# A change to a kernel

A Trainium2 kernel in raw Bass. Each change is traced through the code before it is run; then its result is given, and at the end why.

## The inputs

From the reference program:

~~~python
D_MODEL = 1024
BATCH = 1
SEQ = 256
DEPTH = 2
CTX_LEN = 256
GRID_W = 64
N_DIR = 2
N_BRANCH = 3
BRANCH_WIDTH = 512
RMS_EPS = 1e-6
NEG_INF = -1e30
RWKV_HEAD = 64
RWKV_HEADS = BRANCH_WIDTH // RWKV_HEAD
RWKV_DECAY_LORA = 64
RWKV_A_LORA = 64
RWKV_V_LORA = 32
RWKV_G_LORA = 128
RWKV_LNX_EPS = 64e-5
NA_HEAD = 64
NA_HEADS = BRANCH_WIDTH // NA_HEAD
NA_WIN_R = 8
NA_WIN_C = 16
NA_QC = 16
NA_BAND = NA_QC + NA_WIN_C
NA_NCB = GRID_W // NA_QC
MLSTM_HEADS = 4
MLSTM_DQK = 64
MLSTM_DV = BRANCH_WIDTH // MLSTM_HEADS
MLSTM_CHUNK = 64
GATE_CAP = 15.0
ROPE_ROT = MLSTM_DQK // 4
ROPE_BASE = 10000.0
N_EXPERTS = 64
TOP_K = 8
N_GROUPS = 8
TOPK_GROUPS = 4
D_EXPERT = 128
D_SHARED = 256
ROUTED_SCALE = 2.5
RWKV_COLS = 3 * BRANCH_WIDTH + N_DIR * RWKV_DECAY_LORA + N_DIR * RWKV_A_LORA + RWKV_G_LORA
NA_COLS = 3 * BRANCH_WIDTH
MLSTM_QK = MLSTM_HEADS * MLSTM_DQK
MLSTM_COLS = 2 * MLSTM_QK + 2 * BRANCH_WIDTH + 2 * N_DIR * MLSTM_HEADS
GATE_COLS = N_BRANCH * D_MODEL
~~~

The reference program's inputs, by name, type and shape:

~~~text
x: float32 [1, 256, 1024]
c: float32 [1, 1024]
ctx: float32 [1, 256, 1024]
c_ctx: float32 [1024]
w_ada: float32 [2, 1024, 6144]
b_ada: float32 [2, 6144]
norm1_g: float32 [2, 1024]
norm2_g: float32 [2, 1024]
w_in: float32 [2, 1024, 8080]
rw_mu: float32 [2, 1920]
rw_w0: float32 [2, 2, 512]
rw_w2: float32 [2, 2, 64, 512]
rw_a0: float32 [2, 2, 512]
rw_a2: float32 [2, 2, 64, 512]
rw_k_k: float32 [2, 512]
rw_k_a: float32 [2, 512]
rw_r_k: float32 [2, 8, 64]
rw_g2: float32 [2, 128, 512]
rw_lnx_g: float32 [2, 512]
rw_lnx_b: float32 [2, 512]
rw_v0: float32 [1, 512]
rw_v1: float32 [1, 512, 32]
rw_v2: float32 [1, 32, 512]
na_qn_g: float32 [2, 64]
na_kn_g: float32 [2, 64]
na_rpb: float32 [2, 8, 15, 31]
ml_i_bias: float32 [2, 2, 4]
ml_f_bias: float32 [2, 2, 4]
ml_norm_g: float32 [2, 512]
w_branch: float32 [2, 3, 512, 1024]
w_out: float32 [2, 1024, 1024]
moe_router: float32 [2, 1024, 64]
moe_bias: float32 [2, 64]
moe_w_gate: float32 [2, 64, 1024, 128]
moe_w_up: float32 [2, 64, 1024, 128]
moe_w_down: float32 [2, 64, 128, 1024]
sh_w_gate: float32 [2, 1024, 256]
sh_w_up: float32 [2, 1024, 256]
sh_w_down: float32 [2, 256, 1024]
~~~

## The kernel

This version passes the check below. Parts that the changes do not touch are left out, as marked.

~~~python
from contextlib import ExitStack
import numpy as np
import concourse.bass as bass
from concourse import mybir
F32 = mybir.dt.float32
U32 = mybir.dt.uint32
ALU = mybir.AluOpType
ACT = mybir.ActivationFunctionType
AX = mybir.AxisListType
P = 128
D = 1024
KD = D // P
SEQ = 256
CTX = 256
T = CTX + SEQ
# ... lines 16 to 18 left out
GRID_W = 64
HD = 64
HEADS = C // HD
# ... lines 22 to 32 left out
SLOTS = 128
# ... lines 34 to 36 left out
RING = 8
# ... lines 38 to 49 left out
    at = 0
# ... lines 51 to 59 left out
    at = 0
# ... lines 61 to 69 left out
def constants():
    c = np.zeros((P, NCST), np.float32)
    def put(name, a):
        at, n = CST[name]
# ... lines 74 to 106 left out
    row = np.arange(P)[:, None]
# ... lines 108 to 117 left out
class Signal:
    def __init__(self, sem, base=0):
        self.sem = sem
        self.base = base
    def at(self, n):
        return self.base + n
    def advance(self, n):
        self.base += n
class Kit:
    def __init__(self, nc):
        self.nc, self.free, self.used, self.count = nc, [], [], 0
    def signals(self, *names, fresh=False):
        out = []
        for n in names:
            self.count += 1
            if fresh or not self.free:
                s = Signal(self.nc.alloc_semaphore(f"{n}_{self.count}"))
            else:
                s = self.free.pop(0)
            if not fresh:
                self.used.append(s)
            out.append(s)
        return out
    def end_stage(self):
        self.free += self.used
        self.used = []
    def cst(self, name, rows=P):
        at, n = CST[name]
        return self.cst_sb[0:rows, at:at + n]
    def par(self, l, name, rows=P):
        at, n = PAR[name]
        return self.par_sb[0:rows, l * NPAR + at:l * NPAR + at + n]
ADA_FIRST = 4
ADA_BLOCKS = [(l, b) for l in range(DEPTH) for b in range(12)][ADA_FIRST:]
def finish_modulation(dve, k, l, b, s, psT, turned_view):
    dve.tensor_tensor(k.mod[:, l, s, b * 4:(b + 1) * 4], turned_view, k.par(l, "bada")[:, b * 4:(b + 1) * 4], ALU.add)
def scale_modulation(dve, k, l, b):
    at, g = {2: (1, "n1"), 3: (1, "n1"), 8: (4, "n2"), 9: (4, "n2")}[b]
    for s in range(2):
        last = dve.scalar_tensor_tensor(
# ... lines 158 to 223 stand in the diff
        tmp = ctx.enter_context(nc.sbuf_tensor(f"norm_tmp{l}{which}", [P, KD, T], F32))
# ... lines 225 to 244 stand in the diff
                act.activation(rstd[:, t0:T], ps[:, 0:N], ACT.Sqrt, scale=1.0 / D, bias=k.cst("eps")[:, 0:1]
                               ).then_inc(root_done.sem, 1)
                for c in range(KD):
                    act.wait_ge(scaled.sem, scaled.at(c + 1))
                    for s in range(2):
                        if s * CTX >= t0:
                            last = act.activation(h[:, c, s * CTX:(s + 1) * CTX], tmp[:, c, s * CTX:(s + 1) * CTX],
                                                  ACT.Identity,
                                                  scale=k.mod[:, l, s, scale * KD + c:scale * KD + c + 1],
                                                  bias=k.mod[:, l, s, shift * KD + c:shift * KD + c + 1])
                    last.then_inc(h_done.sem, 1)
            @block.vector
            def _(dve):
                dve.wait_ge(root_done.sem, root_done.at(1))
                dve.reciprocal(rstd[:, t0:T], rstd[:, t0:T])
                dve.drain()
                for c in range(KD):
                    dve.tensor_tensor(tmp[:, c, t0:T], x[:, c, t0:T], rstd[:, t0:T], ALU.mult).then_inc(scaled.sem, 1)
            @block.tensor
            def _(pe):
                for c in range(KD):
                    pe.wait_ge(sq_done.sem, sq_done.at(c + 1))
                    last = pe.matmul(ps[:, 0:N], k.cst("ones"), tmp[:, c, t0:T], start=c == 0, stop=c == KD - 1)
# ... lines 268 to 275 stand in the diff
    NBLK, NB = 10, 6
    ada = ADA_BLOCKS if l == 0 else []
    NA = len(ada)
# ... lines 279 to 290 stand in the diff
        if NA:
            aring = ctx.enter_context(nc.sbuf_tensor("ada_ring2", [P, 3, KD, 512], F32))
            row = ctx.enter_context(nc.sbuf_tensor("mod_row2", [P, 2, P], F32))
# ... lines 294 to 317 stand in the diff
                sp.wait_ge(h_saved.sem, h_saved.at(16))
            @block.tensor
            def _(pe):
                def modulate(a):
                    if a == 0:
                        pe.wait_ge(zeroed.sem, zeroed.at(1))
                    pe.wait_ge(ada_in[a % 3].sem, ada_in[a % 3].at(a // 3 * 16 + 16))
                    if a:
                        pe.wait_ge(ada_out.sem, ada_out.at(a))
                    for c in range(KD):
                        for g in range(4):
                            last = pe.matmul(psA[32 * g:32 * g + 2, 0:P], k.silu[:, c],
                                             aring[:, a % 3, c, g * P:(g + 1) * P], start=c == 0, stop=c == KD - 1)
                    last.then_inc(ada_done.sem, 1)
                def turn(a):
                    pe.wait_ge(ada_out.sem, ada_out.at(a + 1))
                    if a:
                        pe.wait_ge(ada_mod.sem, ada_mod.at(a))
                    pe.transpose(psT[:, 0:P], row[:, a % 2], k.cst("ident")).then_inc(ada_turned.sem, 1)
                for j in range(NBLK):
                    pe.wait_ge(win_in[j % 2].sem, win_in[j % 2].at(j // 2 * 16 + 16))
                    for m in range(4):
                        n = 4 * j + m
                        if n >= NB:
                            pe.wait_ge(tile_out.sem, tile_out.at(n - NB + 1))
                        for c in range(KD):
                            if j < 8:
                                last = pe.matmul(ps[:, n % NB, first(n):T], ring[:, j % 2, c, m * P:(m + 1) * P],
                                                 h[:, c, first(n):T], start=c == 0, stop=c == KD - 1)
                            else:
                                last = pe.matmul(ps[:, n % NB], h[:, c, m * P:(m + 1) * P], ring[:, j % 2, c],
                                                 start=c == 0, stop=c == KD - 1)
                        last.then_inc(tile_done.sem, 1)
                        if NA and m % 2:
                            a = 2 * j + m // 2
                            if a:
                                turn(a - 1)
                            modulate(a)
                if NA:
                    turn(NA - 1)
            @block.scalar
            def _(act):
                def row_out(a):
                    act.wait_ge(ada_done.sem, ada_done.at(a + 1))
                    if a >= 2:
                        act.wait_ge(ada_turned.sem, ada_turned.at(a - 1))
                    act.activation(row[:, a % 2], psA[:, 0:P], ACT.Copy).then_inc(ada_out.sem, 1)
                for n in range(4 * NBLK):
                    act.wait_ge(tile_done.sem, tile_done.at(n + 1))
                    if n < 36:
                        dst = (pr if n < 16 else pn if n < 32 else vna)[:, n % (16 if n < 32 else 4), first(n):T]
                        act.activation(dst, ps[:, n % NB, first(n):T], ACT.Copy).then_inc(tile_out.sem, 1)
                    else:
                        act.activation(vml[:, n % 4, :, 0:P], ps[:, n % NB].rearrange("p (h v) -> p h v", h=ML_HEADS),
                                       ACT.Copy).then_inc(tile_out.sem, 1)
                    if NA and n % 2:
                        row_out(n // 2)
            @block.vector
            def _(dve):
                if l == DEPTH - 1:
                    for n in (*range(R_T, R_T + KC), GD_T):
                        dve.memset(pr[:, n, 0:CTX], 0.0)
                if NA:
                    dve.memset(psA[:], 0.0).then_inc(zeroed.sem, 1)
                for a, (ml, b) in enumerate(ada):
                    dve.wait_ge(ada_turned.sem, ada_turned.at(a + 1))
                    for s in range(2):
                        finish_modulation(dve, k, ml, b, s, psT, psT[:, s:P:32])
                    dve.drain()
# ... lines 387 to 393 stand in the diff
            s.advance(16 * len(range(j, NA, 3)))
def stage_attention(nc, k, l, pn, vna):
    qt0 = 0 if l == 0 else 2
    NP = HEADS // 2
    units = [(hp, qt) for hp in range(NP) for qt in range(qt0, 4)]
    NU = len(units)
    (bias_in, sq_done, qsq_done, ksum_ps, qsum_ps, logged, rk_done, rq_done, normed, s_ps, s_out, max_done, exp_done, t_done,
     pt_out, o_ps, o_scaled, o_turned, o_out) = k.signals(
        "na_bias_in", "na_ksq", "na_qsq", "na_ksum", "na_qsum", "na_log", "na_rk", "na_rq", "na_normed", "na_scores",
        "na_scores_out", "na_max", "na_exp", "na_turned", "na_turned_out", "na_pv", "na_pv_scaled", "na_pv_turned",
        "na_pv_out")
    def nk(v):
        return CTX if units[v][1] < 2 else T
    with ExitStack() as ctx:
        def sb(name, shape):
            return ctx.enter_context(nc.sbuf_tensor(f"na_{name}{l}", shape, F32))
        bias = sb("bias", [P, HEADS, 2, SEQ])
        ksq = sb("ksq", [P, NP, T])
        qsq = sb("qsq", [P, NP, T])
        rk = sb("rk", [P, NP, T])
# ... lines 414 to 421 left out
        psS = ctx.enter_context(nc.psum_tensor(f"na_psS{l}", [P, 4, 512], F32))
        psT = ctx.enter_context(nc.psum_tensor(f"na_psT{l}", [P, 2, 4, P], F32))
        psO = ctx.enter_context(nc.psum_tensor(f"na_psO{l}", [P, 2, 512], F32))
        psQ = psO[:, 0, 0:4 * HEADS].rearrange("p (q h) -> p q h", q=4)
        mixed = psO[:, :, 0:P].rearrange("p b (h n) -> p b h n", h=2)
        with nc.Block(no_gpsimd_drain=True) as block:
            @block.sync
            def _(sp):
                sp.dma_start(bias[:], k.d_nab[l].rearrange("p (h q n) -> p h q n", h=HEADS, q=2)
                             ).then_inc(bias_in.sem, 16)
            @block.scalar
            def _(act):
                for i in range(NP):
                    act.activation(ksq[:, i], pn[:, NK_T + i], ACT.Square).then_inc(sq_done.sem, 1)
# ... lines 436 to 442 left out
                for i in range(NP):
                    act.wait_ge(logged.sem, logged.at(i + 1))
                    act.activation(rk[:, i], rk[:, i], ACT.Exp, scale=-0.5).then_inc(rk_done.sem, 1)
                act.wait_ge(logged.sem, logged.at(NP + 1))
                act.activation(rq[:, qt0:4], rq[:, qt0:4], ACT.Exp, scale=-0.5).then_inc(rq_done.sem, 1)
                def weigh(v):
                    act.wait_ge(max_done.sem, max_done.at(v + 1))
                    for e in range(2):
                        last = act.activation(s[:, v % 3, e, 0:nk(v)], s[:, v % 3, e, 0:nk(v)], ACT.Exp,
                                              bias=neg[:, v, e:e + 1], accum_out=tot[:, v, e:e + 1])
                    last.then_inc(exp_done.sem, 1)
                def turned_out(v):
                    for e in range(2):
# ... lines 456 to 459 left out
                        act.activation(pt[:, e, 0:n], psT[:, e, 0:n], ACT.Copy).then_inc(pt_out.sem, 1)
# ... lines 461 to 474 left out
            def _(dve):
# ... lines 476 to 488 left out
                def scores_out(v):
# ... lines 490 to 493 left out
                    for e in range(2):
                        bank, scale = 2 * (v % 2) + e, rq[:, qt, 2 * hp + e:2 * hp + e + 1]
# ... lines 496 to 504 left out
                def scaled(v):
# ... lines 506 to 519 left out
            def _(pe):
                for i in range(NP):
                    pe.wait_ge(sq_done.sem, sq_done.at(i + 1))
                    pe.matmul(psS[:, i], k.cst("blk"), ksq[:, i], start=True, stop=True).then_inc(ksum_ps.sem, 1)
# ... lines 524 to 539 left out
                def turn(v):
                    pe.wait_ge(exp_done.sem, exp_done.at(v + 1))
                    for e in range(2):
                        if v:
                            pe.wait_ge(pt_out.sem, pt_out.at(2 * v - 1 + e))
                        for j in range(nk(v) // P):
                            last = pe.transpose(psT[:, e, j], s[:, v % 3, e, j * P:(j + 1) * P], k.cst("ident"))
                        last.then_inc(t_done.sem, 1)
                def mix(v):
# ... lines 549 to 578 left out
def stage_mlstm(nc, k, l, pr, pn, vml):
# ... lines 580 to 587 left out
    NG = 3 if l == 0 else 2
    c0 = q0 * P
    with ExitStack() as ctx:
        def sb(name, shape):
            return ctx.enter_context(nc.sbuf_tensor(f"ml_{name}{l}", shape, F32))
        def pp(name, shape):
            return ctx.enter_context(nc.psum_tensor(f"ml_{name}{l}", shape, F32))
# ... lines 595 to 617 left out
        psT = pp("psT", [P, 2, 512])
# ... lines 619 to 628 left out
        with nc.Block(no_gpsimd_drain=True) as block:
            @block.sync
            def _(sp):
                sp.dma_start(mc[:], k.d_mlc).then_inc(cst_in.sem, 16)
            @block.gpsimd
            def _(pool):
                for d in range(2):
                    pool.memset(w[:, d], 0.0)
                pool.memset(vml[:, :, :, P:MV], 1.0).then_inc(zeroed.sem, 1)
            @block.scalar
            def _(act):
# ... lines 640 to 655 left out
                act.wait_ge(zeroed.sem, zeroed.at(1))
# ... lines 657 to 661 left out
                for u, (h, d) in enumerate(units):
                    row = d * 4 + h
                    def diagonal(i):
                        act.wait_ge(arg_done.sem, arg_done.at(u + 1))
                        n, cols = w_at(i, i)
                        return act.activation(w[:, d, n, cols], arg[:, d, i * P:(i + 1) * P], ACT.Exp,
                                              bias=gT[:, i, row:row + 1])
                    def full(i, j):
                        n, cols = w_at(i, j)
                        return act.activation(w[:, d, n, cols], bs[:, d, j * P:(j + 1) * P], ACT.Exp,
                                              bias=gT[:, i, row:row + 1])
# ... lines 673 to 675 left out
                    act.activation(bs[:, d, c0:T], psB[:, c0:T], ACT.Copy).then_inc(bs_done.sem, 1)
# ... lines 677 to 695 left out
            def _(dve):
# ... lines 697 to 720 left out
                dve.tensor_scalar(gc[:], g[:, 0:CTX], F[:, CTX - 1:CTX], None, ALU.add).then_inc(b_done.sem, 1)
                dve.wait_ge(cst_in.sem, cst_in.at(16))
# ... lines 723 to 782 left out
            def _(pe):
# ... lines 784 to 794 left out
                pe.wait_ge(cst_in.sem, cst_in.at(16))
# ... lines 796 to 813 left out
                def mix(u):
# ... lines 815 to 844 left out
def stage_rwkv_features(nc, k, l, pr, sg, aa, kk, ka, g):
# ... lines 846 to 854 left out
    with ExitStack() as ctx:
        def sb(name, shape):
            return ctx.enter_context(nc.sbuf_tensor(f"rf_{name}{l}", shape, F32))
# ... lines 858 to 868 left out
        ps = ctx.enter_context(nc.psum_tensor(f"rf_ps{l}", [P, 4, 512], F32))
# ... lines 870 to 873 left out
        with nc.Block(no_gpsimd_drain=True) as block:
            @block.sync
            def _(sp):
                sp.dma_start(lw[:], k.d_lora[l]).then_inc(w_in.sem, 16)
                if l:
                    sp.dma_start(vf[:], k.d_vf).then_inc(vf_moved.sem, 16)
                else:
                    sp.wait_ge(shifted.sem, shifted.at(NT))
                    sp.dma_start(k.d_vf, pr[:, V_T:V_T + KC]).then_inc(vf_moved.sem, 16)
                    sp.wait_ge(vf_moved.sem, vf_moved.at(16))
            @block.scalar
            def _(act):
# ... lines 886 to 892 left out
                for n, (kind, d, c) in enumerate(jobs):
                    act.wait_ge(lora_done.sem, lora_done.at(n + 1))
                    if kind == "w":
                        last = act.activation(sg[:, d, c], ps[:, n % 4], ACT.Sigmoid,
                                              bias=k.par(l, "w0")[:, d * KC + c:d * KC + c + 1])
                    elif kind == "a":
                        last = act.activation(aa[:, d, c], ps[:, n % 4], ACT.Sigmoid,
                                              bias=k.par(l, "a0")[:, d * KC + c:d * KC + c + 1])
# ... lines 901 to 993 left out
def stage_rwkv_scan(nc, k, l, pr, pn, sg, aa, kk, ka, y):
# ... lines 995 to 998 left out
    sem = [dict(zip(names, k.signals(*[f"scan{d}_{n}" for n in names]))) for d in range(2)]
# ... lines 1000 to 1003 left out
    with ExitStack() as ctx:
        def sb(name, shape):
            return [ctx.enter_context(nc.sbuf_tensor(f"sc_{name}{l}{d}", shape, F32)) for d in range(2)]
# ... lines 1007 to 1019 left out
        at = sb("at", [P, KC, L])
        cm = [pr[:, WD_T:WD_T + 3].rearrange("p a (b c n) -> p (a b) c n", b=2, c=KC),
              ctx.enter_context(nc.sbuf_tensor(f"sc_cm{l}", [P, 6, KC, L], F32))[:]]
# ... lines 1023 to 1028 left out
        S = sb("S", [P, KC, L])
        wl = [sb(f"wl{b}", [P, KC]) for b in range(2)]
        ps = [ctx.enter_context(nc.psum_tensor(f"sc_ps{l}{d}", [P, 4, 512], F32)) for d in range(2)]
# ... lines 1032 to 1042 left out
        psS = [half(d, 2, 1) for d in range(2)]
# ... lines 1044 to 1117 left out
            def _(pool):
                for n in range(1, NST):
                    for d in range(2):
                        operands(pool, d, n)
# ... lines 1122 to 1256 left out
                                last.then_inc(sem[d]["turned"].sem, 1)
# ... lines 1258 to 1305 left out
def stage_rwkv_readout(nc, k, l, pr, aa, ka, g, y):
    (y_sum, mean_ps, cen, sq_done, var_ps, logged, root_done, both_a, bon_in, bon_ps, bon_out, scaled, affine, out_done) = \
        k.signals("ro_ysum", "ro_mean", "ro_centred", "ro_sq", "ro_var", "ro_log", "ro_root", "ro_both_a", "ro_bonus_in",
                  "ro_bonus", "ro_bonus_out", "ro_scaled", "ro_affine", "ro_out")
    t0 = 0 if l == 0 else CTX
    N = T - t0
    with ExitStack() as ctx:
        def sb(name, n):
            return ctx.enter_context(nc.sbuf_tensor(f"ro_{name}{l}", [P, n, N], F32))
# ... lines 1315 to 1318 left out
        with nc.Block(no_gpsimd_drain=True) as block:
            @block.gpsimd
            def _(pool):
                for c in range(KC):
                    pool.tensor_tensor(t1[:, c], aa[:, 0, c, t0:T], aa[:, 1, c, t0:T], ALU.add).then_inc(both_a.sem, 1)
# ... lines 1324 to 1353 left out
            def _(act):
                for c in range(KC):
                    act.wait_ge(cen.sem, cen.at(c + 1))
                    act.activation(sq[:, c], y[:, 0, c, t0:T], ACT.Square).then_inc(sq_done.sem, 1)
                for c in range(KC):
                    act.wait_ge(var_ps.sem, var_ps.at(c + 1))
                    act.activation(root[:, c], psV[:, c, 0:N], ACT.Ln, scale=1.0 / HD, bias=k.cst("eps")[:, 1:2]
                                   ).then_inc(logged.sem, 1)
                for c in range(KC):
                    act.wait_ge(logged.sem, logged.at(c + 1))
                    act.activation(root[:, c], root[:, c], ACT.Exp, scale=-0.5).then_inc(root_done.sem, 1)
                for c in range(KC):
                    act.wait_ge(scaled.sem, scaled.at(c + 1))
                    act.activation(y[:, 0, c, t0:T], y[:, 0, c, t0:T], ACT.Identity, scale=k.par(l, "lg")[:, c:c + 1],
                                   bias=k.par(l, "lb")[:, c:c + 1]).then_inc(affine.sem, 1)
            @block.tensor
            def _(pe):
                for c in range(KC):
                    pe.wait_ge(y_sum.sem, y_sum.at(c + 1))
                    if c >= 2:
                        pe.wait_ge(cen.sem, cen.at(c - 1))
                    pe.matmul(psM[:, c % 2, 0:N], k.cst("blk"), y[:, 0, c, t0:T], start=True, stop=True
                              ).then_inc(mean_ps.sem, 1)
                for c in range(KC):
                    pe.wait_ge(sq_done.sem, sq_done.at(c + 1))
                    pe.matmul(psV[:, c, 0:N], k.cst("blk"), sq[:, c], start=True, stop=True).then_inc(var_ps.sem, 1)
                for c in range(KC):
                    pe.wait_ge(bon_in.sem, bon_in.at(c + 1))
                    if c >= 2:
                        pe.wait_ge(bon_out.sem, bon_out.at(c - 1))
                    pe.matmul(psB[:, c % 2, 0:N], k.cst("blk"), bon[:, c], start=True, stop=True
                              ).then_inc(bon_ps.sem, 1)
# ... lines 1386 to 1388 left out
def stage_merge(nc, k, l, pr, pn, x, h, t0, x_source):
    N = T - t0
    (bw0, bw1, gw0, gw1, wo_in, x_in, hx_in, g_done, g_out, y_done, y_out, merged, o_done, x_done) = k.signals(
        "mg_b_in0", "mg_b_in1", "mg_g_in0", "mg_g_in1", "mg_wo_in", "mg_x_in", "mg_hx_in", "mg_gate", "mg_gate_out", "mg_y",
        "mg_y_out", "mg_merged", "mg_o", "mg_x")
    b_in, g_in = (bw0, bw1), (gw0, gw1)
    NG, NB = 3 * KD, 3 * KC
    with ExitStack() as ctx:
        ring = ctx.enter_context(nc.sbuf_tensor(f"mg_ring{l}", [P, 2, NG + NB, P], F32))
# ... lines 1398 to 1406 left out
            def _(sp):
                def load_branch(m):
                    sp.dma_start(ring[:, m % 2, NG:], k.d_mg[l, m].rearrange("p (k n) -> p k n", n=P)[:, NG:]
                                 ).then_inc(b_in[m % 2].sem, 16)
                def load_gates(m):
                    sp.dma_start(ring[:, m % 2, 0:NG], k.d_mg[l, m].rearrange("p (k n) -> p k n", n=P)[:, 0:NG]
                                 ).then_inc(g_in[m % 2].sem, 16)
                load_branch(0)
                sp.dma_start(h[:, :, t0:T], k.d_h[:, :, t0:T]).then_inc(hx_in.sem, 16)
                load_gates(0)
                load_gates(1)
                load_branch(1)
                sp.dma_start(wo[:], k.d_wo[l]).then_inc(wo_in.sem, 16)
                sp.dma_start(x[:, :, t0:T], x_source[:, :, t0:T]).then_inc(x_in.sem, 16)
                for m in range(2, KD):
                    sp.wait_ge(g_done.sem, g_done.at(3 * (m - 1)))
                    load_gates(m)
                    sp.wait_ge(y_done.sem, y_done.at(3 * (m - 1)))
                    load_branch(m)
# ... lines 1426 to 1462 left out
            def _(act):
                for m in range(KD):
                    if m:
                        act.wait_ge(merged.sem, merged.at(m))
                    for b in range(3):
                        act.wait_ge(g_done.sem, g_done.at(3 * m + b + 1))
                        act.activation(gate[:, b, 0:N], psG[:, b, 0:N], ACT.Sigmoid).then_inc(g_out.sem, 1)
# ... lines 1470 to 1501 left out
def stage_moe(nc, k, l, x, t0, gj, ring, h):
    N = T - t0
    NTT = N // P
    NE, GS = E_ROUTED, E_ROUTED // GROUPS
# ... lines 1506 to 1520 left out
    with ExitStack() as ctx:
        def sb(name, shape, dt=F32):
            return ctx.enter_context(nc.sbuf_tensor(f"rt_{name}{l}", shape, dt))
# ... lines 1524 to 1574 left out
        psT = ctx.enter_context(nc.psum_tensor(f"xp_psT{l}", [P, 2, KD, SLOTS], F32))
        psG = ctx.enter_context(nc.psum_tensor(f"xp_psG{l}", [P, 2, 512], F32))
        psY = ctx.enter_context(nc.psum_tensor(f"xp_psY{l}", [P, 2, 512], F32))
        bank = psT[:].rearrange("p s (q c) n -> p (s q) (c n)", q=2)
        psS = bank[:, 0, 0:NTT * NE].rearrange("p (t e) -> p t e", e=NE)
# ... lines 1580 to 1600 left out
        with nc.Block() as block:
# ... lines 1602 to 1604 left out
            def _(sp):
# ... lines 1606 to 1616 left out
                with sp.Fori(0, R) as r:
                    for u, (pair, n, e0) in enumerate(UNITS):
                        for s in range(1 + pair):
# ... lines 1620 to 1626 left out
                            which = sp.value_load(perm[0:1, at:at + 1], min_val=0, max_val=NE - 1)
# ... lines 1628 to 1631 left out
            def _(pool):
# ... lines 1633 to 1635 left out
                pool.memset(k.scratch[:, 3:4], 0.0).then_inc(out1.sem, 1)
# ... lines 1637 to 1641 left out
                def gather(r, u):
                    pool.wait_ge(turned.sem, rows_free(r, u))
# ... lines 1644 to 1672 left out
            def _(pe):
# ... lines 1674 to 1706 left out
                pe.matmul(psKey, k.cst("ones", NE), dg[:], start=True, stop=True).then_inc(key_ps.sem, 1)
# ... lines 1708 to 1734 left out
                with pe.Fori(0, R) as r:
                    def turn(u):
                        pe.wait_ge(g_in[u % AHEAD].sem, rows_in(r, u))
                        if u == 1:
                            pe.wait_ge(gj_done.sem, gj_done.at(1))
                        for c in range(KD):
                            last = pe.transpose(psT[:, u % 2, c], xg[:, u % AHEAD, c * P:(c + 1) * P], k.cst("ident"))
                        last.then_inc(turned.sem, 1)
# ... lines 1743 to 1756 left out
                    def flip(u):
# ... lines 1758 to 1760 left out
                        pe.transpose(psG[:, u % 2, 2 * P:3 * P], a[:, u % 2], k.cst("ident")).then_inc(flipped.sem, 1)
# ... lines 1762 to 1790 left out
            def _(act):
                act.wait_ge(scored.sem, scored.at(1))
                act.activation(sc[:], psS, ACT.Sigmoid).then_inc(score_out.sem, 1)
                for tt in range(NTT):
                    for q in range(2):
# ... lines 1796 to 1798 left out
                        act.activation(ht[:, tt % 2, q * 4:q * 4 + 4], psH[:, q], ACT.Copy).then_inc(ht_out.sem, 1)
# ... lines 1800 to 1804 left out
                with act.Fori(0, R) as r:
                    def tokens_out(u):
                        act.wait_ge(turned.sem, n_at(r, u) + AHEAD + 1)
# ... lines 1808 to 1816 left out
                    def rows_out(u):
                        act.wait_ge(y_done.sem, n_at(r, u) + NU + 1)
                        act.wait_ge(stored[u % OUT].sem, out_free(r, u))
                        act.activation(y[:, u % OUT, 0:512], psY[:, 0], ACT.Copy).then_inc(out0.sem, 1)
# ... lines 1821 to 1830 left out
            def _(dve):
# ... lines 1832 to 1906 left out
                dve.tensor_scalar(dg[:], k.cst("ident", NE)[:, 0:NE], key[0:NE], None, ALU.mult).then_inc(keyed.sem, 1)
# ... lines 1908 to 1984 left out
                with dve.Fori(0, R) as r:
# ... lines 1986 to 1994 left out
                    def rows_out(u):
                        dve.wait_ge(y_done.sem, n_at(r, u) + NU + 1)
                        dve.wait_ge(stored[u % OUT].sem, out_free(r, u))
                        dve.tensor_copy(y[:, u % OUT, 512:D], psY[:, 1]).then_inc(out1.sem, 1)
# ... lines 1999 to 2031 left out
def stage_combine(nc, k, l, x, t0, gj):
    N = T - t0
    NTT = N // P
    SL, PER = 4, 2
    NL = NTT * TOP_K // PER
    y_in = k.signals(*[f"cb_y{j}" for j in range(SL)])
    summed, turned, x_done, out_done = k.signals("cb_summed", "cb_turned", "cb_x", "cb_out")
    with ExitStack() as ctx:
        yg = ctx.enter_context(nc.sbuf_tensor(f"cb_yg{l}", [P, SL, PER, D], F32))
        acc = ctx.enter_context(nc.sbuf_tensor(f"cb_acc{l}", [P, 2, D], F32))
        ps = ctx.enter_context(nc.psum_tensor(f"cb_ps{l}", [P, 2, KD, P], F32))
        d_y = k.d_y.rearrange("(t p g j) n -> t g p j n", p=P, g=TOP_K // PER, j=PER)
        with nc.Block() as block:
            @block.sync
            def _(sp):
                for m in range(NL):
                    if m >= SL:
                        sp.wait_ge(summed.sem, summed.at(PER * (m - SL + 1)))
                    sp.dma_start(yg[:, m % SL], d_y[m // (NL // NTT), m % (NL // NTT)]).then_inc(y_in[m % SL].sem, 16)
                if l == DEPTH - 1:
                    sp.wait_ge(x_done.sem, x_done.at(NTT))
                    sp.dma_start(k.d_out, x[:, :, CTX:T]).then_inc(out_done.sem, 16)
                    sp.wait_ge(out_done.sem, out_done.at(16))
            @block.vector
            def _(dve):
                def residual(tt):
                    dve.wait_ge(turned.sem, turned.at(tt + 1))
# ... lines 2059 to 2065 left out
                for tt in range(NTT):
                    for j in range(TOP_K):
# ... lines 2068 to 2071 left out
                        row = yg[:, m % SL, j % PER]
# ... lines 2073 to 2084 left out
            def _(pe):
                for tt in range(NTT):
                    pe.wait_ge(summed.sem, summed.at(8 * (tt + 1)))
                    if tt >= 2:
                        pe.wait_ge(x_done.sem, x_done.at(tt - 1))
                    for c in range(KD):
                        last = pe.transpose(ps[:, tt % 2, c], acc[:, tt % 2, c * P:(c + 1) * P], k.cst("ident"))
                    last.then_inc(turned.sem, 1)
        for j in range(SL):
            y_in[j].advance(16 * NL // SL)
        for s, n in zip((summed, turned, x_done, out_done), (8 * NTT, NTT, NTT, 16 * (l == DEPTH - 1))):
            s.advance(n)
def hybrid_backbone_kernel(nc, d):
    k = Kit(nc)
    k.d_cst, k.d_par, k.d_mlc, k.d_xin, k.d_c, k.d_ada = (d[n] for n in ("cst", "par", "mlc", "xin", "c", "ada"))
    k.d_win, k.d_mg, k.d_wo, k.d_lora, k.d_nab = (d[n] for n in ("win", "mg", "wo", "lora", "nab"))
    k.d_rt, k.d_moe, k.d_out = d["rt"], d["moe"], d["out"]
    k.d_x = nc.dram_tensor("x_keep", (P, KD, T), F32).ap()
    k.d_h = nc.dram_tensor("h_keep", (P, KD, T), F32).ap()
    k.d_vf = nc.dram_tensor("v_first", (P, KC, T), F32).ap()
    k.d_ht = nc.dram_tensor("h_rows", (T, D), F32).ap()
    k.d_y = nc.dram_tensor("y_rows", (T * TOP_K, D), F32).ap()
    with ExitStack() as top:
        def keep(name, shape, dt=F32):
            return top.enter_context(nc.sbuf_tensor(name, shape, dt))
        k.cst_sb = keep("cst", [P, NCST])
        k.par_sb = keep("par", [P, DEPTH * NPAR])
# ... lines 2112 to 2119 stand in the diff
            t0 = 0 if l < DEPTH - 1 else CTX
            with ExitStack() as lay:
                pr = lay.enter_context(nc.sbuf_tensor(f"pr{l}", [P, 16, T], F32))
# ... lines 2123 to 2130 stand in the diff
                    stage_attention(nc, k, l, pn, vna)
                    k.end_stage()
                    stage_mlstm(nc, k, l, pr, pn, vml)
                    k.end_stage()
                with ExitStack() as rw:
                    def big(name, shape):
                        return rw.enter_context(nc.sbuf_tensor(f"{name}{l}", shape, F32))
                    sg = big("decay", [P, 2, KC, T])
                    aa = big("aa", [P, 2, KC, T])
                    kk = big("kkn", [P, KC, T])
                    ka = big("kka", [P, KC, T])
                    g = big("gg", [P, KC, T])
                    stage_rwkv_features(nc, k, l, pr, sg, aa, kk, ka, g)
                    k.end_stage()
                    stage_rwkv_scan(nc, k, l, pr, pn, sg, aa, kk, ka, sg)
                    k.end_stage()
                    stage_rwkv_readout(nc, k, l, pr, aa, ka, g, sg)
                    k.end_stage()
                with nc.sbuf_tensor(f"h2_{l}", [P, KD, T], F32) as h:
                    stage_merge(nc, k, l, pr, pn, x, h, t0, k.d_x if l else k.d_xin)
                    k.end_stage()
            NTT = (T - t0) // P
            with nc.sbuf_tensor(f"gj{l}", [P, NTT * 8], F32) as gj:
                with nc.sbuf_tensor(f"moe_ring{l}", [P, RING, 3 * KD, P], F32) as ring:
                    h = ring[:, RING - 4:RING - 2].rearrange("p s c n -> p (s c n)")[:, 0:KD * T].rearrange(
                        "p (c t) -> p c t", c=KD)
                    stage_norm(nc, k, l, 2, x, h, t0)
                    k.end_stage()
                    stage_moe(nc, k, l, x, t0, gj, ring, h)
                    k.end_stage()
                stage_combine(nc, k, l, x, t0, gj)
                k.end_stage()
def layout(i):
# ... lines 2164 to 2179 left out
    blocks = [r, kk, v, np.concatenate([lora, gt], -1), nq, nk_, np.concatenate([mq, mk], -1), mo, nv, mv]
# ... lines 2181 to 2207 left out
    row, col = t // GRID_W, t % GRID_W
# ... lines 2209 to 2240 left out
~~~

## The check

Each version is built for the chip and then run in the instruction-level simulator with its race detector on. The run must end, and the outputs must be finite and agree with the reference within bounds. A version can fail by a data race, a semaphore race, a deadlock, NaN or inf, wrong values, a read of memory that it has not written, or a refusal by the build. The simulator fills memory that was never written with NaN and refuses most reads of bytes that still belong to an earlier tile. The race detector takes semaphore waits and drains, with what follows from them, as order. Queue order serves between TensorE's matmuls and transposes, except in the row-tile case below; on another engine it does not order a compute instruction's write after an earlier compute instruction's read, whatever the distance. It also counts as data races, when nothing orders them, two engines on one PSUM bank and 32-partition quadrant, reads included; two matmuls from different row tiles of one tiling mode into one bank and quadrant; and two Pool instructions in which different Q7 cores both read or both write the same 16 partitions, the cores being counted from each operand's start partition. A wait on an engine's compute instruction covers its earlier compute instructions. Most reads of SBUF or PSUM bytes last written under another tensor's name are refused, padding included.

## Change 1, to the kernel above

~~~diff
--- before.py
+++ after.py
@@ -158,66 +158,112 @@
             out=k.mod[:, l, s, b * 4:(b + 1) * 4], in0=k.mod[:, l, s, b * 4:(b + 1) * 4], scalar=1.0,
             in1=k.par(l, g)[:, b * 4 - at * KD:(b + 1) * 4 - at * KD], op0=ALU.add, op1=ALU.mult)
     return last
-def stage_modulation(nc, k):
-    cst_in, silu, zeroed, block_done, row_out, turned, *ada_in = k.signals(
-        "ada_cst_in", "ada_silu", "ada_zeroed", "ada_block", "ada_row", "ada_turned",
-        *[f"ada_in{j}" for j in range(ADA_FIRST)])
+def load_projection(sp, k, l, j):
+    sp.dma_start(k.win_ring[:, j % 2], k.d_win[l, j].rearrange("p (k n) -> p k n", k=KD)
+                 ).then_inc(k.win_in[j % 2].sem, 16)
+def stage_start(nc, k, x, h, pr):
+    (cst_in, x_in0, x_in1, silu, zeroed, block_done, row_out, turned, ready, sq_done, sum_done, root_done, scaled, *ada_in) = \
+        k.signals(
+            "start_cst_in", "start_x_in0", "start_x_in1", "ada_silu", "ada_zeroed", "ada_block", "ada_row", "ada_turned",
+            "start_modulation", "start_sq", "start_sum", "start_root", "start_scaled",
+            *[f"ada_in{j}" for j in range(ADA_FIRST)])
+    x_in = (x_in0, x_in1)
     with ExitStack() as ctx:
-        ring = ctx.enter_context(nc.sbuf_tensor("ada_ring", [P, ADA_FIRST, KD, 512], F32))
+        tmp = ctx.enter_context(nc.sbuf_tensor("start_tmp", [P, KD, T], F32))
+        rstd = ctx.enter_context(nc.sbuf_tensor("start_rstd", [P, T], F32))
+        ring = ctx.enter_context(nc.sbuf_tensor("ada_ring", [P, 2, KD, 512], F32))
         cv = ctx.enter_context(nc.sbuf_tensor("cv", [P, KD, 2], F32))
         sg = ctx.enter_context(nc.sbuf_tensor("cv_sig", [P, KD, 2], F32))
-        row = ctx.enter_context(nc.sbuf_tensor("mod_row", [P, 512], F32))
-        ps = ctx.enter_context(nc.psum_tensor("mod_ps", [P, 512], F32))
-        psT = ctx.enter_context(nc.psum_tensor("modT_ps", [P, 4, P], F32))
+        row = ctx.enter_context(nc.sbuf_tensor("mod_row", [P, 2, P], F32))
+        psS = ctx.enter_context(nc.psum_tensor("start_ps", [P, 512], F32))
+        ps = ctx.enter_context(nc.psum_tensor("mod_ps", [P, 2, 512], F32))
+        psT = ctx.enter_context(nc.psum_tensor("modT_ps", [P, ADA_FIRST, 512], F32))
+        blocks = [pr[:, 0:8].rearrange("p a t -> p (a t)").rearrange("p (k n) -> p k n", k=KD),
+                  pr[:, 8:16].rearrange("p a t -> p (a t)").rearrange("p (k n) -> p k n", k=KD), ring[:, 0], ring[:, 1]]
         with nc.Block(no_gpsimd_drain=True) as block:
             @block.sync
             def _(sp):
                 sp.dma_start(cv[:], k.d_c).then_inc(cst_in.sem, 16)
-                for j in range(ADA_FIRST):
-                    sp.dma_start(ring[:, j], k.d_ada[0, j].rearrange("p (k n) -> p k n", k=KD)
-                                 ).then_inc(ada_in[j].sem, 16)
                 sp.dma_start(k.cst_sb[:], k.d_cst).then_inc(cst_in.sem, 16)
                 sp.dma_start(k.par_sb[:], k.d_par).then_inc(cst_in.sem, 16)
+                for i in range(2):
+                    sp.dma_start(x[:, 4 * i:4 * i + 4], k.d_xin[:, 4 * i:4 * i + 4]).then_inc(x_in[i].sem, 16)
+                for j in range(ADA_FIRST):
+                    sp.dma_start(blocks[j], k.d_ada[0, j].rearrange("p (k n) -> p k n", k=KD)).then_inc(ada_in[j].sem, 16)
+                load_projection(sp, k, 0, 0)
+                load_projection(sp, k, 0, 1)
             @block.scalar
             def _(act):
                 act.wait_ge(cst_in.sem, cst_in.at(48))
                 act.activation(sg[:], cv[:], ACT.Sigmoid).then_inc(silu.sem, 1)
-                act.wait_ge(block_done.sem, block_done.at(1))
-                act.activation(row[:], ps[:], ACT.Copy).then_inc(row_out.sem, 1)
+                for c in range(KD):
+                    act.wait_ge(x_in[c // 4].sem, x_in[c // 4].at(16))
+                    act.activation(tmp[:, c], x[:, c], ACT.Square).then_inc(sq_done.sem, 1)
+                act.wait_ge(sum_done.sem, sum_done.at(1))
+                act.activation(rstd[:], psS[:], ACT.Sqrt, scale=1.0 / D, bias=k.cst("eps")[:, 0:1]).then_inc(root_done.sem, 1)
+                for j in range(ADA_FIRST):
+                    act.wait_ge(block_done.sem, block_done.at(j + 1))
+                    if j >= 2:
+                        act.wait_ge(turned.sem, turned.at(j - 1))
+                    act.activation(row[:, j % 2], ps[:, j % 2, 0:P], ACT.Copy).then_inc(row_out.sem, 1)
+                act.wait_ge(scaled.sem, scaled.at(KD))
+                act.wait_ge(ready.sem, ready.at(1))
+                for c in range(KD):
+                    act.activation(h[:, c, 0:CTX], tmp[:, c, 0:CTX], ACT.Identity, scale=k.mod[:, 0, 0, KD + c:KD + c + 1],
+                                   bias=k.mod[:, 0, 0, c:c + 1])
             @block.tensor
             def _(pe):
+                pe.wait_ge(cst_in.sem, cst_in.at(48))
+                for c in range(KD):
+                    pe.wait_ge(sq_done.sem, sq_done.at(c + 1))
+                    last = pe.matmul(psS[:], k.cst("ones"), tmp[:, c], start=c == 0, stop=c == KD - 1)
+                last.then_inc(sum_done.sem, 1)
                 pe.wait_ge(silu.sem, silu.at(2))
                 pe.wait_ge(zeroed.sem, zeroed.at(1))
+                def turn(j):
+                    pe.wait_ge(row_out.sem, row_out.at(j + 1))
+                    pe.transpose(psT[:, j, 0:P], row[:, j % 2], k.cst("ident")).then_inc(turned.sem, 1)
                 for j in range(ADA_FIRST):
                     pe.wait_ge(ada_in[j].sem, ada_in[j].at(16))
-                for c in range(KD):
-                    for j in range(ADA_FIRST):
-                        last = pe.matmul(ps[32 * j:32 * j + 2], k.silu[:, c], ring[:, j, c], start=c == 0,
-                                         stop=c == KD - 1)
-                last.then_inc(block_done.sem, 1)
-                pe.wait_ge(row_out.sem, row_out.at(1))
-                for q in range(4):
-                    last = pe.transpose(psT[:, q], row[:, q * P:(q + 1) * P], k.cst("ident"))
-                last.then_inc(turned.sem, 1)
+                    if j >= 2:
+                        pe.wait_ge(row_out.sem, row_out.at(j - 1))
+                    for c in range(KD):
+                        for g in range(4):
+                            last = pe.matmul(ps[32 * g:32 * g + 2, j % 2, 0:P], k.silu[:, c],
+                                             blocks[j][:, c, g * P:(g + 1) * P], start=c == 0, stop=c == KD - 1)
+                    last.then_inc(block_done.sem, 1)
+                    turn(j)
             @block.vector
             def _(dve):
                 dve.memset(ps[:], 0.0).then_inc(zeroed.sem, 1)
                 dve.wait_ge(silu.sem, silu.at(1))
                 dve.tensor_tensor(k.silu[:], sg[:], cv[:], ALU.mult).then_inc(silu.sem, 1)
-                dve.wait_ge(turned.sem, turned.at(1))
-                for s in range(2):
-                    for b in range(ADA_FIRST):
-                        finish_modulation(dve, k, 0, b, s, psT, psT[:, :, 32 * b + s])
+                dve.wait_ge(root_done.sem, root_done.at(1))
+                dve.reciprocal(rstd[:], rstd[:])
+                dve.drain()
+                for c in range(KD):
+                    dve.tensor_tensor(tmp[:, c], x[:, c], rstd[:], ALU.mult).then_inc(scaled.sem, 1)
+                for b in range(ADA_FIRST):
+                    dve.wait_ge(turned.sem, turned.at(b + 1))
+                    for s in range(2):
+                        finish_modulation(dve, k, 0, b, s, psT, psT[:, b, s:P:32])
                 dve.drain()
                 for b in (2, 3):
                     scale_modulation(dve, k, 0, b)
-        for s, n in zip((cst_in, silu, zeroed, block_done, row_out, turned), (48, 2, 1, 1, 1, 1)):
+                dve.drain()
+                dve.memset(k.scratch[:, 0:1], 0.0).then_inc(ready.sem, 1)
+                for c in range(KD):
+                    dve.tensor_scalar(h[:, c, CTX:T], tmp[:, c, CTX:T], k.mod[:, 0, 1, KD + c:KD + c + 1],
+                                      k.mod[:, 0, 1, c:c + 1], ALU.mult, ALU.add)
+        for s, n in zip((cst_in, x_in0, x_in1, silu, zeroed, block_done, row_out, turned, ready, sq_done, sum_done, root_done,
+                         scaled),
+                        (48, 16, 16, 2, 1, ADA_FIRST, ADA_FIRST, ADA_FIRST, 1, KD, 1, 1, KD)):
             s.advance(n)
         for s in ada_in:
             s.advance(16)
-def stage_norm(nc, k, l, which, x, h, t0, x_source=None, x_home=None):
-    sq_done, sum_done, root_done, scaled, h_done, x_in, x_saved = k.signals(
-        "norm_sq", "norm_sum", "norm_root", "norm_scaled", "norm_h", "norm_x_in", "norm_x_saved")
+def stage_norm(nc, k, l, which, x, h, t0, x_home=None):
+    sq_done, sum_done, root_done, scaled, h_done, x_saved = k.signals(
+        "norm_sq", "norm_sum", "norm_root", "norm_scaled", "norm_h", "norm_x_saved")
     N = T - t0
     shift, scale = (0, 1) if which == 1 else (3, 4)
     with ExitStack() as ctx:
@@ -225,20 +271,15 @@
         rstd = ctx.enter_context(nc.sbuf_tensor(f"norm_rstd{l}{which}", [P, T], F32))
         ps = ctx.enter_context(nc.psum_tensor(f"norm_ps{l}{which}", [P, 512], F32))
         with nc.Block(no_gpsimd_drain=True) as block:
-            if x_source is not None:
-                @block.sync
-                def _(sp):
-                    for c in range(KD):
-                        sp.dma_start(x[:, c], x_source[:, c]).then_inc(x_in.sem, 16)
             if x_home is not None:
                 @block.sync
                 def _(sp):
+                    load_projection(sp, k, l, 0)
+                    load_projection(sp, k, l, 1)
                     sp.dma_start(x_home, x[:]).then_inc(x_saved.sem, 16)
                     sp.wait_ge(x_saved.sem, x_saved.at(16))
             @block.scalar
             def _(act):
-                if x_source is not None:
-                    act.wait_ge(x_in.sem, x_in.at(16 * KD))
                 for c in range(KD):
                     act.activation(tmp[:, c, t0:T], x[:, c, t0:T], ACT.Square).then_inc(sq_done.sem, 1)
                 act.wait_ge(sum_done.sem, sum_done.at(1))
@@ -268,8 +309,6 @@
                 last.then_inc(sum_done.sem, 1)
         for s, n in zip((sq_done, sum_done, root_done, scaled, h_done), (KD, 1, 1, KD, KD)):
             s.advance(n)
-        if x_source is not None:
-            x_in.advance(16 * KD)
         if x_home is not None:
             x_saved.advance(16)
 def stage_projection(nc, k, l, h, pr, pn, vna, vml):
@@ -279,12 +318,11 @@
     late = {R_T + c for c in range(KC)} | {GD_T} | {16 + t for t in (*range(NQ_T, NQ_T + 4), MQ_T, MQ_T + 1, *range(MO_T, MO_T + 4))}
     def first(n):
         return CTX if l == DEPTH - 1 and n in late else 0
-    win0, win1, tile_done, tile_out, h_saved, ada0, ada1, ada2, zeroed, ada_done, ada_out, ada_turned, ada_mod = k.signals(
-        "win_in0", "win_in1", "win_tile", "win_out", "h_saved", "ada_in0", "ada_in1", "ada_in2", "ada_zeroed",
+    tile_done, tile_out, h_saved, ada0, ada1, ada2, zeroed, ada_done, ada_out, ada_turned, ada_mod = k.signals(
+        "win_tile", "win_out", "h_saved", "ada_in0", "ada_in1", "ada_in2", "ada_zeroed",
         "ada_block", "ada_row", "ada_turned", "ada_mod")
-    win_in, ada_in = (win0, win1), (ada0, ada1, ada2)
+    win_in, ada_in, ring = k.win_in, (ada0, ada1, ada2), k.win_ring
     with ExitStack() as ctx:
-        ring = ctx.enter_context(nc.sbuf_tensor(f"win_ring{l}", [P, 2, KD, 512], F32))
         ps = ctx.enter_context(nc.psum_tensor(f"win_ps{l}", [P, NB, 512], F32))
         psA = ctx.enter_context(nc.psum_tensor(f"win_psA{l}", [P, 512], F32))
         psT = ctx.enter_context(nc.psum_tensor(f"win_psT{l}", [P, 512], F32))
@@ -294,24 +332,19 @@
         with nc.Block(no_gpsimd_drain=True) as block:
             @block.sync
             def _(sp):
-                def load(j):
-                    sp.dma_start(ring[:, j % 2], k.d_win[l, j].rearrange("p (k n) -> p k n", k=KD)
-                                 ).then_inc(win_in[j % 2].sem, 16)
                 def load_ada(a):
                     if a < NA:
                         if a >= 3:
                             sp.wait_ge(ada_done.sem, ada_done.at(a - 2))
                         sp.dma_start(aring[:, a % 3], k.d_ada[ada[a][0], ada[a][1]].rearrange("p (k n) -> p k n", k=KD)
                                      ).then_inc(ada_in[a % 3].sem, 16)
-                load(0)
-                load(1)
                 sp.dma_start(k.d_h, h[:]).then_inc(h_saved.sem, 16)
                 load_ada(0)
                 load_ada(1)
                 for j in range(2, NBLK):
                     load_ada(2 * j - 2)
                     sp.wait_ge(tile_done.sem, tile_done.at(4 * (j - 1)))
-                    load(j)
+                    load_projection(sp, k, l, j)
                     load_ada(2 * j - 1)
                 for a in range(2 * NBLK - 2, NA):
                     load_ada(a)
@@ -387,7 +420,7 @@
                     if b in (2, 3, 8, 9):
                         scale_modulation(dve, k, ml, b)
                     dve.memset(k.scratch[:, 0:1], 0.0).then_inc(ada_mod.sem, 1)
-        for s, n in zip((win0, win1, tile_done, tile_out, h_saved, zeroed, ada_done, ada_out, ada_turned, ada_mod),
+        for s, n in zip((*win_in, tile_done, tile_out, h_saved, zeroed, ada_done, ada_out, ada_turned, ada_mod),
                         (80, 80, 40, 40, 16, NA > 0, NA, NA, NA, NA)):
             s.advance(n)
         for j, s in enumerate(ada_in):
@@ -2112,8 +2145,7 @@
         k.mod = keep("mod", [P, DEPTH, 2, 6 * KD])
         k.scratch = keep("scratch", [P, 8])
         k.silu = keep("cv_silu", [P, KD, 2])
-        stage_modulation(nc, k)
-        k.end_stage()
+        k.win_in = k.signals("win_in0", "win_in1", fresh=True)
         pn = keep("pn", [P, 16, T])
         x = pn[:, NK_T:NK_T + KD]
         for l in range(DEPTH):
@@ -2123,8 +2155,12 @@
                 with ExitStack() as mix:
                     vna = mix.enter_context(nc.sbuf_tensor(f"vna{l}", [P, 4, C], F32))
                     vml = mix.enter_context(nc.sbuf_tensor(f"vml{l}", [P, 4, ML_HEADS, MV], F32))
+                    k.win_ring = mix.enter_context(nc.sbuf_tensor(f"win_ring{l}", [P, 2, KD, 512], F32))
                     with nc.sbuf_tensor(f"h1_{l}", [P, KD, T], F32) as h:
-                        stage_norm(nc, k, l, 1, x, h, 0, x_source=None if l else k.d_xin, x_home=k.d_x if l else None)
+                        if l:
+                            stage_norm(nc, k, l, 1, x, h, 0, x_home=k.d_x)
+                        else:
+                            stage_start(nc, k, x, h, pr)
                         k.end_stage()
                         stage_projection(nc, k, l, h, pr, pn, vna, vml)
                         k.end_stage()
~~~

### Trace

1. Hunks in order.
 - `stage_modulation` becomes `stage_start`. It loads x, squares it, sums it, forms the modulation of blocks 0 to 3, and writes h. New buffers are `start_tmp`, `start_rstd`, `ada_ring` (now 2 slots) and `mod_row` `[P, 2, P]`. PSUM is `start_ps` (1 bank), `mod_ps` (2) and `modT_ps` (4). Two ada blocks lie in `pr`. There are 17 signals.
 - `load_projection` is a new helper on `k.win_ring` and `k.win_in`.
 - `stage_norm` drops `x_source` and `x_in`. With `x_home` it issues window loads 0 and 1.
 - `stage_projection` loses its own ring, its win signals and `load(0)`, `load(1)`.
 - `advance` now uses `*win_in`.
 - The top level makes `k.win_in` fresh, places `win_ring{l}` in `mix`, and branches on `l`.

2. Start-stage loads. `cst_in` gets three DMAs and is waited at 48 by ACT and PE, so no partial count is used. `x_in[0]` and `x_in[1]` get one DMA each and ACT waits `x_in[c // 4]` at 16: c=0 to 3 use the first, c=4 to 7 the second, which match the slices 0:4 and 4:8. Each `ada_in[j]` has one DMA.

3. Is an ada block in `pr` the right size? `pr[:, 0:8]` flattens to 8*512 = 4096 elements, and `KD` times 512 is 4096. `pr[:, 8:16]` is the other half. `pr` is allocated before `mix`, so it is live. Projection later writes all 16 tiles from column 0 at l=0, after PE's waits on both DMAs and the block end. The name is the same, so no foreign-name read arises.

4. Sum of squares. ACT writes `tmp[:, c]` and increments `sq_done`. PE waits c+1 and does eight matmuls into `psS[:]`, 512 fp32, exactly one bank. `sum_done` sits on the last. ACT waits 1, reads psS, writes rstd and gives `root_done`. DVE waits it, takes the reciprocal in place, drains, then overwrites `tmp[:, c]`. Could that write meet a PE read? The `root_done` wait follows `sum_done`, which covers all eight matmuls. DVE's read of x has no own wait on `x_in`, but ACT waited for both halves before `Square` 7, and the chain through `sq_done`, `sum_done` and `root_done` carries that.

5. Modulation loops. PE waits `silu.at(2)` and `zeroed.at(1)`. The memset covers both banks of `ps`.
 - j=0: 32 matmuls write partitions 32g:32g+2 of bank 0, columns 0:128; `block_done` 1. ACT copies to row 0, `row_out` 1; PE `turn(0)` waits 1 and transposes into psT bank 0, `turned` 1.
 - j=1: bank 1, row 1.
 - j=2: PE waits `row_out.at(1)`, already met; ACT waits `turned.at(1)`, the reader of row 0, before rewriting it.
 - j=3: the waits are at 2; `row_out` and `turned` reach 4.
 ACT and PE never share a bank: PE blocks in `turn(j)` until the copy has finished.

6. Are the four interleaved groups in one bank safe with `start=c == 0`? The Trainium skill (PSUM page) puts the cleared zero region at bank times written quadrants, and each g has its own quadrant, so they do not clear each other. All use the full row range, hence only column tiles differ. The rows outside 32g:32g+2 are copied to `row` as memset zeros, so the identity transpose meets no NaN.

7. Transposed view. psT[n, b, 32g+s] is output g*128+n for stream s. `psT[:, b, s:P:32]` gives columns s, s+32, s+64, s+96, four values, going to `k.mod[:, 0, s, 4b:4b+4]`. The last, b=3, fills 12:16. DVE waits `turned.at(b + 1)` and reads bank b, while PE writes only later banks. `modT_ps` has a whole bank per block, so the quadrant rule holds.

8. Modulation into h. DVE drains, scales b=2 and 3 (columns 8:16), drains, then increments `ready` through the scratch memset. ACT waits `scaled.at(KD)` and `ready.at(1)`, reads scale at KD+c and shift at c for stream 0, and writes 0:CTX. DVE writes CTX:T with stream 1, op `mult` then `add`. The column ranges are disjoint. DVE's own tmp writes precede two drains, so the same-engine read-after-write that the Trainium skill warns of (VectorE page) is closed. The scalar operands are fp32 SBUF columns beginning at partition 0; no quadrant mismatch.

9. Cycle of waits? ACT: cst, squares, sum, `root_done`, then `block_done`. PE: sum before silu 2. DVE: memset, silu 2, root, scaled, turned, ready. Silu 2 needs only ACT's first sigmoid. Each wait points to work issued earlier on its engine without depending on the waiter; no ring forms.

10. Advances: 48, 16, 16, 2, 1, 4, 4, 4, 1, 8, 1, 1, 8 against the increments counted above: equal. The four `ada_in` advance 16 each.

11. Window signals. `fresh=True` keeps them out of `used`, so `end_stage` never gives them away while loads are in flight. Layer 0: loads 0 and 1 in `stage_start` raise each to 16, and PE in projection waits `at(16)` for j=0 and 1. Load 2 comes after `tile_done.at(4)`, with PE already past the first wait; j=8 brings win_in[0] to 80, j=9 brings win_in[1] to 80. Advance 80. Layer 1: `stage_norm` with `x_home` issues the same two at base 80. The which=2 call has no `x_home`, so no stray load.

12. Does the load in flight across the block end hit reused bytes? `win_ring` is held by `mix`, entered before h1 and released after mLSTM; the norm and start temporaries sit elsewhere. All other start DMAs are waited. The unsignalled final h writes rely on the block's end; the removed code likewise ended with unsignalled `k.mod` writes read by ACT next, and PE and SP enter projection only past that barrier.

13. x at layer 0: d_xin is unchanged and merge reloads from it, so dropping the old source path loses nothing.

14. Space in KiB: pn 32, pr 32, vna 8, vml about 8, window 32, h 16, tmp 16, rstd 2, ring 32, row 1: about 179, plus small constants whose widths are left out. Projection had about 177 already with its 48 KiB `aring`. Attention now carries 32 more: 112 plus bias 16, three 8s, and scores 12 or so, well below 208. The mLSTM sizes are left out, so that total cannot be formed. PSUM in start is 7 of 8 banks.

15. Weighing: no fault was found. The riskiest new access is the window DMA issued in one block and read in another; it is closed by `pe.wait_ge(win_in[j % 2].sem, ...)` with the fresh, persistent signals. A remaining doubt is mLSTM space with the ring held. The forecast is that this version should pass.

Verdict before the run: it passes the check (chance of passing: 86 in 100).

### Result

The version passed the check. It also gave the right result on a Trainium2 chip.

## Why change 1 passed

A near version failed with a data race:

~~~text
PsumBankConflict: PSUM bank conflict (core 0): PE WRITE(modT_ps) and the earlier DVE READ(modT_ps) both use PSUM bank 3, partitions 0-31, and nothing orders them: the earlier instruction is DVE instruction #13 and engine PE is only synchronized with DVE instructions through #2.
Prior Instruction I-286 : DVE TensorTensor out=[dt.float32@mod_set+48:[[192, 128], [1, 4]]] in=[dt.float32@modT_ps_set+1:[[512, 128], [32, 4]], dt.float32@par_set+16:[[254, 128], [1, 4]]] op=AluOpType.add 
[cut]
~~~

From that version to this one:

~~~diff
--- before.py
+++ after.py
@@ -178,5 +178,5 @@
         psS = ctx.enter_context(nc.psum_tensor("start_ps", [P, 512], F32))
         ps = ctx.enter_context(nc.psum_tensor("mod_ps", [P, 2, 512], F32))
-        psT = ctx.enter_context(nc.psum_tensor("modT_ps", [P, ADA_FIRST, P], F32))
+        psT = ctx.enter_context(nc.psum_tensor("modT_ps", [P, ADA_FIRST, 512], F32))
         blocks = [pr[:, 0:8].rearrange("p a t -> p (a t)").rearrange("p (k n) -> p k n", k=KD),
                   pr[:, 8:16].rearrange("p a t -> p (a t)").rearrange("p (k n) -> p k n", k=KD), ring[:, 0], ring[:, 1]]
@@ -223,5 +223,5 @@
                 def turn(j):
                     pe.wait_ge(row_out.sem, row_out.at(j + 1))
-                    pe.transpose(psT[:, j], row[:, j % 2], k.cst("ident")).then_inc(turned.sem, 1)
+                    pe.transpose(psT[:, j, 0:P], row[:, j % 2], k.cst("ident")).then_inc(turned.sem, 1)
                 for j in range(ADA_FIRST):
                     pe.wait_ge(ada_in[j].sem, ada_in[j].at(16))
~~~

The place most easily broken is the transposed modulation. PE issues `turn(j)` for the next block while DVE still reads the last one through `psT[:, b, s:P:32]`. No wait makes PE stay behind that read: PE waits on DVE only through `zeroed` and `silu.at(2)`.

What keeps it right is the shape `[P, ADA_FIRST, 512]`. 512 fp32 values fill a 2 KiB bank, so each block has its own bank, and `turned.at(b + 1)` orders DVE's read after the one transpose into that bank. No later transpose writes there.

The near version had `[P, ADA_FIRST, P]`, that is 4 × 128 × 4 = 2048 bytes, so all four blocks shared one bank. The message names that bank as 3, after one for `start_ps` and two for `mod_ps`. It names DVE's `tensor_tensor` read `modT_ps_set+1` with `[32, 4]`, a stream 1 read of block 0, against a PE write of `modT_ps`, with PE synchronized with DVE only through #2. Disjoint columns do not help. The rule is in the check's text and the message; the Trainium skill (PSUM page) states it too, as a real hardware error. The PE write is likely the transpose of block 1, since its instruction is not printed.

The trace in hindsight. The forecast was right. Step 7 decided it: it found that `modT_ps` has a whole bank per block and that PE writes only later banks, which is exactly what the near version lacked. Step 5 closed the same question for `mod_ps` between PE and ACT.

Step 15 ranked the window DMA as the riskiest access, while the near run shows the `psT` bank split was the tighter place. Step 14 estimated the score buffer, whose allocation is left out, and left mLSTM open; the pass settles that both stages fit. It also settles the window loads that cross a block end on `fresh=True` semaphores.

To carry over. When a batched PE-to-DVE handover through PSUM is split into per-block steps, check whether the blocks share a 2 KiB bank. If nothing orders PE behind DVE's read of the previous block and the blocks use the same 32-partition quadrants, each block needs its own bank.
